# A change to a kernel

A Trainium2 kernel in raw Bass. Each change is traced through the code before it is run; then its result is given, and at the end why.

## The inputs

From the reference program:

~~~python
D_MODEL = 2048
BATCH = 1
SEQ = 512
DEPTH = 1
HEAD_DIM = 64
RWKV_WIDTH = 3 * D_MODEL // 8
POOL_WIDTH = D_MODEL // 4
SB_WIDTH = D_MODEL - RWKV_WIDTH - POOL_WIDTH
D_MIX = RWKV_WIDTH + POOL_WIDTH + SB_WIDTH
RWKV_HEADS = RWKV_WIDTH // HEAD_DIM
SB_HEADS = SB_WIDTH // HEAD_DIM
DECAY_RANK = 64
ICLR_RANK = 64
POOL_WINDOWS = (2, 4, 8, 16)
POOL_GROUPS = len(POOL_WINDOWS)
POOL_GROUP_WIDTH = POOL_WIDTH // POOL_GROUPS
SB_BLOCK = 128
RMS_EPS = 1e-6
GN_EPS = 64e-5
A_COLS = 4 * RWKV_WIDTH + DECAY_RANK + ICLR_RANK
B_COLS = 2 * POOL_WIDTH
C_COLS = 4 * SB_WIDTH
IN_COLS = A_COLS + B_COLS + C_COLS
_first_inputs = first_inputs
_narrow_inputs = first_inputs
DEPTH_2 = 2
CHUNK = 64
N_LEFT_CHUNKS = 8
BAND = (N_LEFT_CHUNKS + 1) * CHUNK
A_HEADS = 16
A_HEAD_DIM = 64
A_WIDTH = A_HEADS * A_HEAD_DIM
MAX_REL = 128
N_REL = 2 * MAX_REL + 1
S5_WIDTH = D_MODEL // 2
S5_GROUP = 16
S5_GROUPS = S5_WIDTH // S5_GROUP
S5_STATE = 64
DT_MIN = 0.001
DT_MAX = 0.1
EPS = 1e-6
def setup_inputs(seed=0):
    out = dict(first_inputs(seed))
    for name, value in second_inputs(seed + 1).items():
        if name != "x":
            out[name + "_2"] = value
    return out
def setup_inputs(seed=0):
    import zlib
    import numpy as np
    out = dict(_drawn_inputs(seed))
    spreads = {}
    factors = {'k_k': 7.946,
     'norm_even_g_2': 8.0,
     'w_in_even_2': 8.0,
     'rel_bias_2': 8.0,
     's5_lambda_re_2': 64.0,
     's5_lambda_im_2': 64.0,
     's5_log_dt_2': 64.0,
     's5_b_re_2': 64.0,
     's5_b_im_2': 64.0,
     's5_c_re_2': 64.0,
     's5_c_im_2': 64.0,
     's5_d_2': 8.0,
     'w_glu_2': 8.0,
     'b_glu_2': 30.462,
     'w_out_even_2': 8.0,
     'norm_odd_g_2': 8.0,
     'w_in_odd_2': 8.0,
     'b_forget_2': 8.0,
     'w_out_odd_2': 8.0}
    for name, (base, spread) in spreads.items():
        noise = np.random.default_rng([zlib.crc32(name.encode()), seed]).standard_normal(out[name].shape)
        drawn = base * np.exp(spread * noise) if base else spread * noise
        out[name] = __import__('jax').numpy.asarray(drawn.astype(out[name].dtype))
    for name, factor in factors.items():
        out[name] = (out[name] * factor).astype(out[name].dtype)
    return out
~~~

## The kernel

This version passes the check below. Parts that the changes do not touch are left out, as marked.

~~~python
from contextlib import ExitStack
import numpy as np
import concourse.bass as bass
from concourse import mybir
F32 = mybir.dt.float32
F32R = mybir.dt.float32r
I32 = mybir.dt.int32
ACT = mybir.ActivationFunctionType
ALU = mybir.AluOpType
AX = mybir.AxisListType
P = 128
T = 512
# ... lines 13 to 16 left out
RW_PAIRS, POOL_GROUPS, SB_PAIRS, EV_PAIRS, ODD_HEADS = 6, 4, 6, 8, 16
N_WDAD = 0
N_RWKV = 1
N_POOL = N_RWKV + 4 * RW_PAIRS
N_SB = N_POOL + 2 * POOL_GROUPS
N_OUT1 = N_SB + 4 * SB_PAIRS
N_U = N_OUT1 + KT
N_ZB = N_U + 8
N_EVEN = N_ZB + 3 * EV_PAIRS
N_GLU = N_EVEN + 2 * EV_PAIRS
# ... lines 27 to 86 left out
def slots(arena, first, count=1):
    return arena[:, first * T:(first + count) * T]
# ... lines 89 to 118 left out
def build_program(nc, stream, x, params, consts, rel_bias, lora, pool_w, s5_b, s5_c, out):
    with ExitStack() as ctx:
# ... lines 121 to 124 left out
        act_hi = sb("act_hi", [P, KT, T], F32R)
        act_lo = sb("act_lo", [P, KT, T], F32R)
# ... lines 127 to 132 left out
        arena = sb("arena", [P, 30 * T])
# ... lines 134 to 138 left out
        ps = ctx.enter_context(nc.psum_tensor("ps", [P, 8, T], F32))
# ... lines 140 to 146 left out
        pe_half = sem("pe_half")
        evac_act = sem("evac_act")
# ... lines 149 to 171 left out
        sb_const = sem("sb_const")
        sb_sq = sem("sb_sq")
# ... lines 174 to 207 left out
        def gemm(pe, n, par, free=None, act_ready=None, halves=(0, 1), outputs=1):
            for h in halves:
                if h == 0 or outputs == 2:
                    if free is not None:
                        pe.wait_ge(free[0], free[1] + (h if outputs == 2 else 0))
                bank = h if outputs == 2 else par
                slot = 2 * par + h
                pe.wait_ge(split_done, n * 2 + h + 1)
                for j in range(HK):
                    kt = j if outputs == 2 else HK * h + j
                    if act_ready is not None and (outputs == 1 or h == 0):
                        pe.wait_ge(act_ready[0], act_ready[1] + kt + 1)
                    dst = ps[:, bank, :]
                    first = kt == 0
                    last = kt == (HK - 1 if outputs == 2 else KT - 1)
                    pe.matmul(dst, w_hi[:, slot, j, :], act_hi[:, kt, :], start=first, stop=False)
                    pe.matmul(dst, w_lo[:, slot, j, :], act_hi[:, kt, :], start=False, stop=False)
                    mm = pe.matmul(dst, w_hi[:, slot, j, :], act_lo[:, kt, :], start=False,
                                   stop=last)
                mm.then_inc(pe_half, 1)
        def gemm_two(pe, n, ready, count, between=None, k0=0, k1=KT):
            if between is None and k0 == 0:
                pe.wait_ge(split_done, n * 2 + 4)
            for kt in range(k0, k1):
# ... lines 232 to 235 left out
                for tile in (n, n + 1):
                    dst, slot = ps[:, tile % 2, :], 2 * (tile % 2) + h
                    a = pe.matmul(dst, w_hi[:, slot, j, :], act_hi[:, kt, :], start=kt == 0, stop=False)
                    pe.matmul(dst, w_lo[:, slot, j, :], act_hi[:, kt, :], start=False, stop=False)
                    b = pe.matmul(dst, w_hi[:, slot, j, :], act_lo[:, kt, :], start=False, stop=kt == KT - 1)
                    if tile == n and j == HK - 1:
                        b.then_inc(pe_half, 1)
                    if tile > n and kt == KT - 1:
                        a.then_inc(pe_half, 1)
                        b.then_inc(pe_half, 1)
# ... lines 246 to 252 left out
        def mix_tile(ft):
            return mix[:, bass.ds(ft * T, T)] if not isinstance(ft, int) else mix[:, ft * T:(ft + 1) * T]
# ... lines 255 to 257 left out
        def accumulate(dve, norm, ft, j):
            dve.wait_ge(norm_sq, ft + (KT * (norm - 1) + 1))
            if isinstance(ft, int) and ft == 0:
# ... lines 261 to 267 left out
        def out_tensor(pe, layer, n0, before):
            pe.wait_ge(evac_act, before)
            gemm_two(pe, n0, mix_lo, KT * layer, k0=EARLY[layer])
            with pe.Fori(1, KT // 2) as two:
                ft = two * 2
                for j in range(2):
                    gemm(pe, ft + (n0 + j), (n0 + j) % 2, free=(evac_dve, ft + (KT * layer + j - 1)))
            norm_tensor(pe, layer + 1)
        def out_vector(dve, layer, n0):
            def pair(ft):
                for j in range(2):
                    dve.wait_ge(res_loaded[j], ft * 8 + (16 * 8 * layer + 16))
                    dve.wait_ge(pe_half, ft * 2 + (2 * (n0 + j) + 2))
                    nc.vector.tensor_tensor(mix_tile(ft + j), ps[:, (n0 + j) % 2, :], res_in[j],
                                            ALU.add).then_inc(evac_dve, 1)
                    if j or not isinstance(ft, int):
# ... lines 284 to 290 left out
        def res_store(act, ft):
            return act.dma_start(residual[bass.ds(ft, 1), :, :].rearrange("a p t -> (a p) t"), mix_tile(ft))
        def square(act, norm, ft, j):
            if not (isinstance(ft, int) and ft < 2):
                act.wait_ge(norm_acc, ft + (KT * (norm - 1) - 1))
            nc.scalar.activation(sq[j], mix_tile(ft), ACT.Square).then_inc(norm_sq, 1)
        def out_scalar(act, layer, n0):
# ... lines 298 to 301 left out
            def tile(ft, j, more=True):
                if more:
                    cast(act, ft * 2 + 2 * (n0 + j + 2), (2 * (n0 + j)) % 4)
# ... lines 305 to 308 left out
                if more:
                    cast(act, ft * 2 + (2 * (n0 + j + 2) + 1), (2 * (n0 + j) + 1) % 4)
# ... lines 311 to 322 left out
        def mix_round(act, tiles):
            for ft in tiles:
                nc.scalar.activation(act_hi[:, ft, :], mix_tile(ft), ACT.Copy).then_inc(mix_hi, 1)
        def mix_rest(pool, layer):
            for ft in range(KT):
                pool.wait_ge(mix_hi, KT * layer + ft + 1)
                nc.gpsimd.tensor_tensor(act_lo[:, ft, :], mix_tile(ft), act_hi[:, ft, :].bitcast(F32),
                                        ALU.subtract).then_inc(mix_lo, 1)
        def mix_split_scalar(act, layer):
            act.wait_ge(pe_half, 2 * (N_OUT1, N_OUT2, N_OUT3)[layer])
            with act.Fori(0, KT) as ft:
                nc.scalar.activation(act_hi[:, bass.ds(ft, 1), :].rearrange("p a t -> p (a t)"),
                                     mix_tile(ft), ACT.Copy).then_inc(mix_hi, 1)
        def mix_split_vector(dve, layer):
            with dve.Fori(0, KT) as ft:
                dve.wait_ge(mix_hi, ft + (KT * layer + 1))
                nc.vector.tensor_tensor(act_lo[:, bass.ds(ft, 1), :].rearrange("p a t -> p (a t)"),
                                        mix_tile(ft),
                                        act_hi[:, bass.ds(ft, 1), :].rearrange("p a t -> p (a t)").bitcast(F32),
                                        ALU.subtract).then_inc(mix_lo, 1)
        def norm_scalar(act, norm):
# ... lines 344 to 348 left out
            with act.Fori(0, KT // 4) as four:
                ft = four * 4
                for j in range(4):
                    act.wait_ge(norm_t, ft + (KT * (norm - 1) + j + 1))
                    nc.scalar.activation(act_hi[:, bass.ds(ft + j, 1), :].rearrange("p a t -> p (a t)"),
                                         norm_in[j], ACT.Copy).then_inc(norm_hi, 1)
        def norm_vector(dve, norm):
# ... lines 356 to 358 left out
            def scaled(ft, j):
                nc.vector.scalar_tensor_tensor(
                    out=norm_in[j], in0=mix_tile(ft + j), scalar=prm[:, bass.ds(ft + (PRM_G + KT * norm + j), 1)],
                    in1=rstd, op0=ALU.mult, op1=ALU.mult).then_inc(norm_t, 1)
            def rest(ft, j):
                dve.wait_ge(norm_hi, ft + (KT * norm + j + 1))
                hi, lo = (t[:, bass.ds(ft + j, 1), :].rearrange("p a t -> p (a t)") for t in (act_hi, act_lo))
                nc.vector.tensor_tensor(lo, norm_in[j % 4], hi.bitcast(F32), ALU.subtract).then_inc(norm_lo, 1)
# ... lines 367 to 382 left out
        def cast(act, m, s):
            if isinstance(m, int) and m < 4:
                act.wait_ge((raw_loaded, first_loaded)[m // 2][s % 2], 16)
            else:
                act.wait_ge(raw_loaded[s % 2], (m - s) * 8 + 16 * (s // 2))
            if not (isinstance(m, int) and m < 4):
# ... lines 389 to 394 stand in the diff
            body().then_inc(evac_act, 1)
            cast(act, n * 2 + 5, (2 * par + 1) % 4)
        x_in = mix[:, :].rearrange("p (b d) -> p b d", b=TB)
# ... lines 398 to 423 left out
        def load_vector(dve):
# ... lines 425 to 432 left out
            for ft in range(KT):
                dve.wait_ge(norm_hi, ft + 1)
                nc.vector.scalar_tensor_tensor(
                    out=act_lo[:, ft, :], in0=ps[:, 2 + ft % 4, :], scalar=gain(0, ft),
                    in1=act_hi[:, ft, :].bitcast(F32), op0=ALU.mult, op1=ALU.subtract).then_inc(norm_lo, 1)
# ... lines 438 to 440 left out
        def load_scalar(act):
# ... lines 442 to 444 left out
            cast(act, 0, 0)
# ... lines 446 to 452 left out
            for m in (2, 1, 3):
                cast(act, m, m)
            act.wait_ge(consts_loaded, 64)
            for ft in range(KT):
                act.wait_ge(x_turned, ft + 1)
                nc.scalar.activation(act_hi[:, ft, :], ps[:, 2 + ft % 4, :], ACT.Copy,
# ... lines 459 to 470 left out
        def pool_tensor(pe):
            for g in range(POOL_GROUPS):
                for n in range(N_POOL + 2 * g + 2, N_POOL + 2 * g + 4):
                    gemm(pe, n, n % 2, free=(evac_act, n - 1))
                if g == 0:
                    pe.wait_ge(pl_const, 32)
                pe.wait_ge(pl_d, g + 1)
                if g >= 1:
# ... lines 479 to 484 stand in the diff
            for g in range(POOL_GROUPS):
                n = N_POOL + 2 * g
                if g >= 1:
                    act.wait_ge(pl_d, g)
                taken(act, n, n % 2, lambda: nc.scalar.activation(pl_raw, ps[:, n % 2, :], ACT.Copy))
                if g >= 1:
# ... lines 491 to 497 stand in the diff
                window = 2 << g
                n = N_POOL + 2 * g
                dve.wait_ge(evac_act, n + 1)
# ... lines 501 to 512 left out
                nc.vector.tensor_tensor(pl_in, mean, pl_raw, ALU.subtract).then_inc(pl_d, 1)
                dve.wait_ge(pl_d, g + 1)
                dve.wait_ge(pl_y, g + 1)
                dve.wait_ge(evac_act, n + 2)
                nc.vector.scalar_tensor_tensor(
                    out=mix_tile(6 + g), in0=ps[:, 2, :], scalar=prm[:, PRM_POOL + g:PRM_POOL + g + 1],
# ... lines 519 to 542 left out
        class Filler:
            def __init__(self, pe, tiles, shift=0):
                self.pe, self.tiles, self.done, self.shift = pe, tiles, 0, shift
            def steps(self, count):
                for step in range(self.done, min(self.done + count, KT * len(self.tiles))):
                    (n, par), kt = self.tiles[step // KT], step % KT
                    h, j = kt // HK, kt % HK
                    if kt == 0:
                        self.pe.wait_ge(evac_act, n - (1 + self.shift))
# ... lines 552 to 554 left out
                    self.pe.matmul(dst, w_hi[:, slot, j, :], act_hi[:, kt, :], start=kt == 0, stop=False)
                    self.pe.matmul(dst, w_lo[:, slot, j, :], act_hi[:, kt, :], start=False, stop=False)
                    mm = self.pe.matmul(dst, w_hi[:, slot, j, :], act_lo[:, kt, :], start=False, stop=kt == KT - 1)
                    if j == HK - 1:
                        mm.then_inc(pe_half, 1)
                self.done += count
            def rest(self):
# ... lines 562 to 569 stand in the diff
                first = Filler(pe, [(n + 2, (N_SB + 2) % 2), (n + 3, (N_SB + 3) % 2)])
# ... lines 571 to 576 stand in the diff
                first.steps(KT - 2)
                pe.wait_ge(evac_act, n + 3)
                for b in range(TB):
                    mm = pe.transpose(ps[:, 7, b * P:(b + 1) * P], sb_v[:, b * P:(b + 1) * P], ident[:])
# ... lines 581 to 592 left out
                if not more:
                    pe.wait_ge(evac_act, N_OUT1)
                    gemm_two(pe, N_OUT1, mix_lo, 0, k0=0, k1=6)
                if isinstance(u, int) and u == 0:
# ... lines 597 to 625 left out
        def sb_scalar(act):
            A, V, S = sb_act, sb_dve, sb_pe
            def take(u, j):
                n = u * 4 + (N_SB + j)
                par = (N_SB + j) % 2
                if j < 3:
# ... lines 632 to 637 stand in the diff
                return nc.scalar.activation((sq_q, sq_k)[j], (sb_q, sb_k)[j], ACT.Square)
            def unit(u, more):
                A.start(u)
# ... lines 641 to 647 left out
                A.mark(nc.scalar.activation(sb_vt, ps[:, 7, :], ACT.Copy), "vn")
# ... lines 649 to 652 left out
                for h in range(2):
                    V.wait(act, f"n{h}", u)
                    A.mark(nc.scalar.activation(sb_l_[h], sb_spt[h], ACT.Exp), f"e{h}")
                    if h == 1:
                        V.wait(act, "vb0", u)
                        A.mark(nc.scalar.activation(sb_hi[0], sb_spt[0], ACT.Copy), "h0")
# ... lines 659 to 661 left out
                A.mark(nc.scalar.activation(sb_hi[1], sb_spt[1], ACT.Copy), "h1")
# ... lines 663 to 678 left out
            act.dma_start(sb_c, consts[:, C_SB:C_SB + T]).then_inc(sb_const, 16)
            for j in range(2):
                take(0, j)
            for j in range(2):
                square(0, j).then_inc(sb_sq, 1)
            act.wait_ge(sb_const, 16)
            nc.scalar.activation(sb_tri, sb_c[:, 2 * P:4 * P], ACT.Copy).then_inc(sb_tri_set, 1)
# ... lines 686 to 689 left out
        def sb_vector(dve):
            A, V, S = sb_act, sb_dve, sb_pe
            tt, ts, stt = nc.vector.tensor_tensor, nc.vector.tensor_scalar, nc.vector.scalar_tensor_tensor
            dve.wait_ge(sb_const, 16)
            def over(view, count):
                return view.rearrange("p (a b) -> p a b", a=1).broadcast_to([P, count, P])
            def unit(u):
# ... lines 697 to 710 left out
                for h in range(2):
# ... lines 712 to 717 left out
                    V.mark(tt(sb_lo[h], sb_spt[h], sb_hi[h].bitcast(F32), ALU.subtract), f"lo{h}")
# ... lines 719 to 724 left out
                dve.wait_ge(evac_act, u * 4 + (N_SB + 4))
                V.mark(tt(mix_tile(u + 10), ps[:, 2, :], sb_gate, ALU.mult), "mix")
# ... lines 727 to 792 left out
        def rw_col(u, j):
            return prm[:, bass.ds(u * RW_COLS + (PRM_RW + j), 1)] if not isinstance(u, int) else \
                prm[:, PRM_RW + u * RW_COLS + j:PRM_RW + u * RW_COLS + j + 1]
        def rwkv_tensor(pe):
            A, V, S = rw_act, rw_dve, rw_pe
            def unit(u, more):
# ... lines 799 to 801 left out
                def fill(count):
# ... lines 803 to 805 left out
                    for step in steps:
                        j, kt = step // KT, step % KT
                        tile, par = n + (4 + j), (N_RWKV + j) % 2
                        if kt == 0:
                            pe.wait_ge(evac_act, n + (3 + j))
# ... lines 811 to 814 left out
                        pe.matmul(dst, w_hi[:, slot, kt % HK, :], act_hi[:, kt, :], start=kt == 0, stop=False)
                        pe.matmul(dst, w_lo[:, slot, kt % HK, :], act_hi[:, kt, :], start=False, stop=False)
                        mm = pe.matmul(dst, w_hi[:, slot, kt % HK, :], act_lo[:, kt, :], start=False,
                                       stop=kt == KT - 1)
                        if kt % HK == HK - 1:
                            mm.then_inc(pe_half, 1)
# ... lines 821 to 1004 left out
        def rwkv_scalar(act):
# ... lines 1006 to 1014 left out
            def unit(u, more):
# ... lines 1016 to 1021 left out
                def evac(j):
                    if more:
                        par = (N_RWKV + j) % 2
                        act.wait_ge(pe_half, (n + j) * 2 + 2)
                        nc.scalar.activation(rw_raw[j], ps[:, par, :], ACT.Copy).then_inc(evac_act, 1)
# ... lines 1027 to 1120 left out
        def rwkv_vector(dve):
# ... lines 1122 to 1128 left out
            dve.wait_ge(evac_act, 1)
# ... lines 1130 to 1135 left out
            def shift(u, j):
# ... lines 1137 to 1142 left out
                dve.wait_ge(evac_act, u * 4 + (j + 2))
# ... lines 1144 to 1264 left out
        bias_rows = nc.dram_tensor("bias_rows", (16, 384), F32, kind="Internal").ap()
        bias_ready = sem("bias_ready")
        bias_stored = sem("bias_stored")
# ... lines 1268 to 1284 left out
        def attention_tensor(pe, at):
            A, V, S = at.act, at.dve, at.pe
            width = P // at.heads
            def unit(u, more):
# ... lines 1289 to 1293 left out
                def early(k0, k1):
                    if not more:
                        if k0 == 0:
                            pe.wait_ge(evac_act, N_OUT3 - at.shift)
                        gemm_two(pe, N_OUT3, mix_lo, KT * at.layer, k0=k0, k1=k1)
                A.wait_before(pe, u)
                pe.wait_ge(evac_act, n + (3 - at.shift))
# ... lines 1301 to 1336 left out
            for j in range(at.heads, 4):
                gemm(pe, at.n0 + j, (at.n0 + j) % 2, free=(evac_act, at.n0 + j - 1 - at.shift))
# ... lines 1339 to 1342 left out
        def attention_scalar(act, at):
            A, V, S = at.act, at.dve, at.pe
            def take(u, j):
                par = (at.n0 + j) % 2
                src = ps[:, par, :]
                def body():
                    if j == 0:
                        return nc.scalar.activation(at_q_in, src, ACT.Copy, scale=at.scale)
                    if j == 3:
                        return nc.scalar.activation(at_gate, src, ACT.Silu)
                    return nc.scalar.activation((at_q_in, at_k_in, at_v_in)[j], src, ACT.Copy)
                taken(act, u * 4 + (at.n0 + j), par, body)
            def unit(u, more):
# ... lines 1356 to 1365 left out
                A.mark(nc.scalar.activation(at_v, ps[:, 7, :], ACT.Copy), "vn")
# ... lines 1367 to 1369 left out
                for h in range(at.heads):
# ... lines 1371 to 1385 left out
                    A.mark(nc.scalar.activation(at_pt, zb, ACT.Copy), f"pt{h}")
# ... lines 1387 to 1402 left out
        def attention_vector(dve, at):
            A, V, S = at.act, at.dve, at.pe
            tt, ts = nc.vector.tensor_tensor, nc.vector.tensor_scalar
            def unit(u):
# ... lines 1407 to 1411 left out
                dve.wait_ge(evac_act, u * 4 + (at.n0 + 1 - at.shift))
                V.mark(nc.vector.tensor_copy(at_q, at_q_in), "qc")
                dve.wait_ge(evac_act, u * 4 + (at.n0 + 2 - at.shift))
                V.mark(nc.vector.tensor_copy(at_k, at_k_in), "kc")
                for h in range(at.heads):
                    S.wait(dve, f"s{h}", u)
                    dve.wait_ge(decay_loaded, u * 16 + 16)
                    for b in range(TB):
                        rows = ps[:, 2 + b, 0:(b + 1) * P]
                        V.mark(tt(rows, rows, at_decay[:, 0:(b + 1) * P], ALU.subtract), f"dc{h}_{b}")
# ... lines 1422 to 1435 left out
                dve.wait_ge(evac_act, u * 4 + (at.n0 + 4 - at.shift))
                V.mark(tt(mix_tile(u + at.tile0), ps[:, 6, :], at_gate, ALU.mult), "mix")
# ... lines 1438 to 1461 left out
        def even_tensor(pe):
            A, V, S = ev_act, ev_dve, ev_pe
            def unit(u, j, more):
                n = u * 2 + N_EVEN
                S.start(u)
                def half(tile, h):
                    if more:
                        gemm(pe, n + 2 + tile, (N_EVEN + tile) % 2, free=(evac_act, n + (tile + 1 - EV_LAST)),
# ... lines 1470 to 1483 left out
                for h in range(2):
                    V.wait(pe, f"sc{h}_3", u)
                    for kb in range(TB):
                        c = ev_block(h, 3 - kb)
                        for qb in range(kb, TB):
                            o = ev_place(h, qb) + kb * P
                            mm = pe.transpose(psf[:, c + (qb - kb) * P:c + (qb - kb + 1) * P],
# ... lines 1491 to 1496 stand in the diff
                        rows = slice(64 * h, 64 * h + 64)
                        o = ev_place(h, 3 - kb)
                        mm = pe.matmul(ps[rows, 2, kb * P:T], ev_v[:, kb * P + 64 * h:kb * P + 64 * h + 64],
# ... lines 1500 to 1506 left out
            def turn(u):
                pe.wait_ge(evac_act, u * 2 + (N_EVEN + 1 - EV_LAST))
# ... lines 1509 to 1515 left out
            with pe.Fori(1, EV_PAIRS // 2 - 1) as two:
                for j in range(2):
                    unit(two * 2 + j, j, True)
            unit(EV_PAIRS - 2, 0, True)
            unit(EV_PAIRS - 1, 1, False)
        def even_scalar(act):
            A, V, S = ev_act, ev_dve, ev_pe
# ... lines 1523 to 1528 stand in the diff
                    act.dma_start(dst, kept_qk[bass.ds(u * 2 + e, 1), :, :].rearrange(
                        "a p t -> (a p) t")).then_inc(qk_loaded[j], 16)
            def unit(u, j, more):
# ... lines 1532 to 1534 left out
                for h in range(2):
                    for b in EV_ORDER:
                        V.wait(act, f"mx{h}_{b or 2}", u)
                        c, o, w = ev_block(h, b), ev_place(h, b), (b + 1) * P
                        A.mark(nc.scalar.activation(ev_p[:, o:o + w], psf[:, c:c + w], ACT.Exp,
                                                    bias=ev_st[:, h, 0, b:b + 1],
# ... lines 1541 to 1546 stand in the diff
                                                psf[:, (2 + 3 * h) * T:(2 + 3 * h) * T + ZW], ACT.Copy), f"pt{h}")
                if more:
                    S.wait(act, "pv", u)
                    values(u + 1)
# ... lines 1551 to 1553 left out
            def values(u):
                act.wait_ge(ev_turned, u + 1)
                nc.scalar.activation(ev_v, ps[:, 7, :], ACT.Copy).then_inc(ev_copied, 1)
# ... lines 1557 to 1564 left out
            with act.Fori(1, EV_PAIRS // 2 - 1) as two:
                for j in range(2):
                    unit(two * 2 + j, j, True)
            unit(EV_PAIRS - 2, 0, True)
            unit(EV_PAIRS - 1, 1, False)
        def even_vector(dve):
            A, V, S = ev_act, ev_dve, ev_pe
            tt, ts = nc.vector.tensor_tensor, nc.vector.tensor_scalar
            def unit(u):
# ... lines 1574 to 1587 left out
                for h in range(2):
                    A.wait(dve, f"e{h}_3", u)
                    V.mark(nc.vector.reciprocal(ev_st[:, h, 2, :], ev_st[:, h, 1, :]), f"rec{h}")
                    V.wait(dve, f"rec{h}", u)
                    for b in range(TB):
# ... lines 1593 to 1598 stand in the diff
                V.finish()
            unit(0)
            unit(1)
            with dve.Fori(1, EV_PAIRS // 2 - 1) as two:
                for j in range(2):
                    unit(two * 2 + j)
# ... lines 1605 to 1613 stand in the diff
            act.dma_start(at_flip, consts[:, C_FLIP:C_FLIP + P]).then_inc(bias_loaded, 16)
        def bias_tensor(pe):
            pe.wait_ge(bias_loaded, 32)
            for j in range(8):
                if j >= 4:
                    pe.wait_ge(bias_copied, j - 3)
                pe.matmul(ps[:, 2 + j % 4, :], at_flip, slots(arena, 18 + j), start=True,
# ... lines 1621 to 1632 stand in the diff
            dve.wait_ge(bias_copied, 8)
            nc.vector.memset(at_bias[0:64, :, 192:256], NEG).then_inc(bias_masked, 1)
            dve.wait_ge(bias_masked, 1)
# ... lines 1636 to 1640 left out
        def forget_scalar(act):
            act.dma_start(at_cmask, consts[:, C_ODD:C_ODD + P]).then_inc(at_const, 16)
            par = N_F % 2
            cast(act, N_F * 2 + 4, (2 * par) % 4)
            act.wait_ge(pe_half, N_F * 2 + 2)
            nc.scalar.activation(fg_t[0], ps[0:FR, par, :], ACT.Identity,
                                 bias=prm[0:FR, PRM_BF:PRM_BF + 1]).then_inc(evac_act, 1)
            cast(act, N_F * 2 + 5, (2 * par + 1) % 4)
# ... lines 1649 to 1654 left out
        def forget_vector(dve):
            dve.wait_ge(at_const, 16)
            dve.wait_ge(evac_act, N_F + 1 - odd.shift)
# ... lines 1658 to 1661 left out
            nc.vector.scalar_tensor_tensor(out=fg_t[2], in0=fg_t[1], scalar=2.0, in1=fg_t[0], op0=ALU.mult,
                                           op1=ALU.subtract).then_inc(fg.sem, 1)
            fg.wait(dve, "l", 0)
            nc.vector.tensor_tensor(fg_t[1], fg_t[1], fg_t[2], ALU.subtract).then_inc(fg.sem, 1)
# ... lines 1666 to 1689 left out
        s5_state = [mix_tile(0), mix_tile(1)]
        s5_m = [mix_tile(k) for k in (2, 3, 6, 7)]
# ... lines 1692 to 1708 left out
        kept_qk = nc.dram_tensor("kept_qk", (2 * EV_PAIRS, P, T), F32, kind="Internal").ap()
# ... lines 1710 to 1716 left out
        def s5_tensor(pe):
# ... lines 1718 to 1768 left out
            def tile(i, par, more=True):
# ... lines 1770 to 1773 left out
                states_in(i, not (isinstance(i, int) and i == 0))
                fill.steps(27)
                direct(i, not (isinstance(i, int) and i == 0))
# ... lines 1777 to 1782 left out
            for n in range(N_U + 2, N_U + S5_TILES):
                if n == N_U + 6:
                    form(0, 0)
                gemm(pe, n, n % 2, free=(evac_act, n - 17))
# ... lines 1787 to 1791 left out
            for n in (N_EVEN, N_EVEN + 1):
                gemm(pe, n, n % 2, free=(evac_act, n - 17))
        def s5_scalar(act):
# ... lines 1795 to 1800 left out
            def take_u(j):
                n = N_U + j
                taken(act, n, n % 2, lambda: nc.scalar.activation(mix_tile(8 + j), ps[:, n % 2, :], ACT.Copy))
            def copy_in(i, later):
                if later:
                    S.wait(act, "direct", i - 1)
                nc.scalar.activation(s5_in.rearrange("p (j m) -> p j m", j=S5_J), chunked(mix_tile(i + 8)),
                                     ACT.Copy).then_inc(s5_copy, 1)
            def matrices(i):
                M.start(i)
                F.wait(act, "turn", i)
                M.mark(nc.scalar.activation(s5_bt.rearrange("p (k w) -> p k w", k=4), ps[:, 2:6, 2 * P:4 * P],
                                            ACT.Copy), "bt")
                F.wait(act, "form", i)
                for k in range(4):
                    rows = slice(32 * k, 32 * k + 32)
                    M.mark(nc.scalar.activation(
                        s5_kd[rows, :, rows], ps[rows, 7, 0:S5_J * 32].rearrange("p (d w) -> p d w", d=S5_J),
                        ACT.Copy), f"kd{k}")
                M.finish()
            def tables(i, par):
                A.start(i)
                if not (isinstance(i, int) and i < 2):
# ... lines 1824 to 1826 left out
                if not (isinstance(i, int) and i == 0):
# ... lines 1828 to 1833 left out
            def gelu(i):
                nc.scalar.activation(mix_tile(i + 8), mix_tile(i + 8), ACT.Gelu_apprx_tanh).then_inc(s5_gelu, 1)
            def spill(i, j, par):
                place, kept, bank = mix_tile(4 + par), spilled[par], (N_ZB + par) % 2
                first = isinstance(i, int) and 3 * i + j < 2
# ... lines 1839 to 1844 left out
                else:
                    taken(act, n, bank, lambda: nc.scalar.activation(place, ps[:, bank, :], ACT.Copy,
                                                                     scale=0.125 if j == 1 else 1.0))
                    to = kept_qk[bass.ds(i * 2 + (j - 1), 1), :, :]
                act.wait_ge(evac_act, n - 15)
# ... lines 1850 to 1882 left out
                for j in (1, 2):
                    tile(two * 2 + j, True, j % 2)
            tile(S5_TILES - 1, True, 1, False)
# ... lines 1886 to 1891 stand in the diff
            ph, tmp = (view.rearrange("p (q m) -> p q m", q=4) for view in (s5_ph, s5_tmp))
            time = s5_time.rearrange("p (a m) -> p a m", a=1).broadcast_to([P, 4, S5_M])
            def tables(i):
# ... lines 1895 to 1902 left out
                then(ts(tmp, tmp, ROUND, None, ALU.subtract), "rs")
# ... lines 1904 to 1906 left out
                then(tt(ph, ph, tmp, ALU.subtract), "ph")
# ... lines 1908 to 1923 left out
        def s5_vector(dve):
# ... lines 1925 to 1928 left out
            def exp(dst, src):
# ... lines 1930 to 1932 left out
                pre.then(ts(k, k, ROUND, 128.0, ALU.subtract, ALU.min))
# ... lines 1934 to 1947 left out
            pre.then(ts(s5_k, s5_k, ROUND, None, ALU.subtract))
# ... lines 1949 to 1955 left out
            pre.then(tt(s5_fh, s5_fl, s5_w3, ALU.subtract))
            pre.then(tt(s5_fh, s5_fl, s5_fh, ALU.subtract))
            pre.then(tt(s5_fl, s5_w3, s5_fh, ALU.subtract))
# ... lines 1959 to 1971 left out
            pre.then(ts(s5_are, pr[1], 1.0, None, ALU.subtract))
# ... lines 1973 to 1978 left out
            pre.then(tt(s5_w1, s5_w1, s5_w2, ALU.subtract))
            pre.then(tt(s5_ci, s5_w1, s5_den, ALU.mult))
            def square(dst, src):
# ... lines 1982 to 1984 left out
                pre.then(tt(pr[dst], s5_w1, s5_w2, ALU.subtract))
            square(2, 1)
            square(4, 2)
            for dst, a, b, op in ((pr[3], pr[1], pi[1], ALU.subtract), (pi[3], pi[1], pr[1], ALU.add)):
# ... lines 1989 to 1999 left out
            pre.done(tt(br, s5_t[0], s5_t[1], ALU.subtract))
# ... lines 2001 to 2007 left out
            def four(view, i):
                return view[:, 4 * i:4 * i + 4] if isinstance(i, int) else view[:, bass.ds(i * 4, 4)]
            def make(i, par):
                K.start(i)
                if not (isinstance(i, int) and i == 0):
                    F.wait(dve, "form", i - 1)
                if not (isinstance(i, int) and i < 2):
                    S.wait(dve, "y", i - 2)
                def powers(e, count):
                    view = s5_pw[e][:, 0:count, 4 * i:4 * i + 4] if isinstance(i, int) else \
                        s5_pw[e][:, 0:count, bass.ds(i * 4, 4)]
                    return view.rearrange("p j (q a) -> p j q a", a=1).broadcast_to([P, count, 4, 16])
                def side(view, count):
                    view = view[:, 64 * i:64 * i + 64] if isinstance(i, int) else view[:, bass.ds(i * 64, 64)]
                    return view.rearrange("p (a q c) -> p a q c", a=1, c=16).broadcast_to([P, count, 4, 16])
                def products(name, view, other, count, dst):
# ... lines 2024 to 2026 left out
                    elif not (isinstance(i, int) and i == 0):
# ... lines 2028 to 2031 left out
                    for e, (a, b, op) in enumerate(((m[0], m[1], ALU.subtract if name == "b" else ALU.add),
                                                    (m[3], m[2], ALU.add if name == "b" else ALU.subtract))):
# ... lines 2034 to 2040 left out
            def rotate(i, par, later):
# ... lines 2042 to 2056 left out
                V.mark(tt(t[2], t[2], t[3], ALU.subtract), "vi")
# ... lines 2058 to 2073 left out
                V.mark(tt(x[0], t[0], t[1], ALU.subtract), "sr")
# ... lines 2075 to 2077 left out
            def output(i):
                S.wait(dve, "y", i)
                u = chunked(mix_tile(i + 8))
                d = prm[:, PRM_SD + i:PRM_SD + i + 1] if isinstance(i, int) else prm[:, bass.ds(i + PRM_SD, 1)]
                stt(out=u, in0=u, scalar=d, in1=ps[:, 6, :].rearrange("p (j m) -> p j m", j=S5_J), op0=ALU.mult,
                    op1=ALU.add).then_inc(s5_out, 1)
            def tile(i, par, more=True):
                rotate(i, par, not (isinstance(i, int) and i == 0))
# ... lines 2086 to 2096 left out
        glu_hi = sem("glu_hi")
        glu_lo = sem("glu_lo")
        glu_mul = sem("glu_mul")
# ... lines 2100 to 2115 stand in the diff
                    cast(act, n * 2 + 4, (2 * n) % 4)
                act.wait_ge(pe_half, n * 2 + h + 1)
                if o >= 2:
                    act.wait_ge(glu_mul, o - 1)
                nc.scalar.activation(glu_sg[h], ps[:, h, :], ACT.Sigmoid,
                                     bias=prm[:, PRM_BGLU + o:PRM_BGLU + o + 1]).then_inc(evac_act, 1)
                if h == 1:
# ... lines 2123 to 2132 stand in the diff
                                        ALU.mult).then_inc(glu_sgm, 1)
                dve.wait_ge(glu_sgm, o + 1)
                nc.vector.tensor_tensor(mix_tile(8 + o), glu_sg[o % 2], glu_gate[o],
# ... lines 2136 to 2147 left out
        def result_scalar(act):
            for ft in range(KT):
                act.wait_ge(out_turned, ft + 1)
                nc.scalar.activation(out_nat[:, :, ft * P:(ft + 1) * P], blocks(ps[:, 2 + ft % 2, :]),
                                     ACT.Copy).then_inc(out_copied, 1)
# ... lines 2153 to 2159 left out
        def _(pool):
# ... lines 2161 to 2163 left out
            def rest(m, s, turn=None):
                pool.wait_ge(cast_done, m + 1 if turn is None else turn + 1)
                src = first_raw if isinstance(m, int) and m in (2, 3) else raw
                nc.gpsimd.tensor_tensor(w_lo[:, s, :, :], src[:, s % 2, :, :],
                                        w_hi[:, s, :, :].bitcast(F32), ALU.subtract).then_inc(split_done, 1)
# ... lines 2169 to 2182 left out
            rests(2 * (N_EVEN + 2), 2 * (N_F + 2))
# ... lines 2184 to 2187 left out
        def _(pe):
# ... lines 2189 to 2204 left out
            out_tensor(pe, 1, N_OUT2, GLU_TAKEN + 8)
# ... lines 2206 to 2213 left out
        def _(act):
            load_scalar(act)
            taken(act, N_WDAD, 0, lambda: nc.scalar.activation(slots(arena, 29), ps[:, 0, :], ACT.Copy))
# ... lines 2217 to 2279 left out
def weight_stream(i):
# ... lines 2281 to 2287 left out
    tiles += [weight_tile(w2, c + P * p) for p in range(EV_PAIRS) for c in (5120, 0, 1024)]
    tiles += [weight_tile(w2, c + P * p) for p in range(EV_PAIRS) for c in (2048, 4096)]
# ... lines 2290 to 2302 left out
    rows = [tiles(i[k].reshape(-1)) for k in ("norm_g", "norm_even_g_2", "norm_odd_g_2", "final_norm_g_2")]
# ... lines 2304 to 2334 left out
~~~

## The check

Each version is built for the chip and then run in the instruction-level simulator with its race detector on. The run must end, and the outputs must be finite and agree with the reference within bounds. A version can fail by a data race, a semaphore race, a deadlock, NaN or inf, wrong values, a read of memory that it has not written, or a refusal by the build. The simulator fills memory that was never written with NaN and refuses most reads of bytes that still belong to an earlier tile.

## Change 1, to the kernel above

~~~diff
--- before.py
+++ after.py
@@ -389,6 +389,12 @@
                 act.wait_ge(pe_half, m - 3)
             src = first_raw if isinstance(m, int) and m in (2, 3) else raw
             nc.scalar.activation(w_hi[:, s, :, :], src[:, s % 2, :, :], ACT.Copy).then_inc(cast_done, 1)
+        def casts_ahead(act, n):
+            for i in range(4):
+                cast(act, n * 2 + 4 + i, (2 * n + i) % 4)
+        def evacuated(act, n, body):
+            act.wait_ge(pe_half, n * 2 + 2)
+            body().then_inc(evac_act, 1)
         def taken(act, n, par, body):
             cast(act, n * 2 + 4, (2 * par) % 4)
             act.wait_ge(pe_half, n * 2 + 2)
@@ -479,6 +485,7 @@
                     pe.wait_ge(pl_mix, g)
                 pe.matmul(ps[:, 2, :], pl_w[:, g, :], pl_in, start=True, stop=True).then_inc(pl_y, 1)
         def pool_scalar(act):
+            act.dma_start(slots(arena, 28)[0:16, 0:257], rel_bias).then_inc(bias_ready, 16)
             act.dma_start(pl_w, pool_w.rearrange("g c d -> c g d")).then_inc(pl_const, 16)
             act.dma_start(slots(arena, 3)[:, 0:POOL_GROUPS * 16],
                           consts[:, C_INV:C_INV + POOL_GROUPS * 16]).then_inc(pl_const, 16)
@@ -491,7 +498,17 @@
                     act.wait_ge(pl_mix, g)
                 n += 1
                 taken(act, n, n % 2, lambda: nc.scalar.activation(pl_gate, ps[:, n % 2, :], ACT.Silu))
+            act.wait_ge(bias_ready, 18)
+            act.dma_start(bias_rows, slots(arena, 27)[0:16, 0:384]).then_inc(bias_stored, 16)
+            act.wait_ge(bias_stored, 16)
+            casts_ahead(act, N_SB)
         def pool_vector(dve):
+            rows, rel = slots(arena, 27)[0:16, 0:384], slots(arena, 28)[0:16, 0:257]
+            dve.wait_ge(bias_ready, 16)
+            nc.vector.memset(rows, 0.0).then_inc(bias_ready, 1)
+            dve.wait_ge(bias_ready, 17)
+            nc.vector.tensor_scalar(rows[:, 127:383], rel[:, 256:0:-1], rel[:, 256:257], None,
+                                    ALU.subtract).then_inc(bias_ready, 1)
             order = Order(dve, pl_dve)
             dve.wait_ge(pl_const, 32)
             for g in range(POOL_GROUPS):
@@ -562,8 +579,6 @@
                 self.steps(KT * len(self.tiles) - self.done)
         def sb_tensor(pe):
             A, V, S = sb_act, sb_dve, sb_pe
-            pe.wait_ge(sb_const, 16)
-            pe.wait_ge(sb_sq, 2)
             def unit(u, more):
                 n = u * 4 + N_SB
                 S.start(u)
@@ -571,6 +586,8 @@
                 after = Filler(pe, [(n + 4, N_SB % 2), (n + 5, (N_SB + 1) % 2)] if more else [])
                 heads = [(h, slice(64 * h, 64 * h + 64)) for h in range(2)]
                 first.steps(4)
+                if isinstance(u, int) and u == 0:
+                    pe.wait_ge(sb_sq, 2)
                 A.wait_before(pe, u)
                 S.mark(pe.matmul(ps[:, 5, :], head_ones[:], sq_q, start=True, stop=True), "sumq")
                 S.mark(pe.matmul(ps[:, 6, :], head_ones[:], sq_k, start=True, stop=True), "sumk")
@@ -632,6 +649,9 @@
                     dst, fn = (sb_q, sb_k, sb_v)[j], ACT.Copy
                 else:
                     dst, fn = sb_gate, ACT.Silu
+                if isinstance(u, int) and u == 0 and j < 2:
+                    evacuated(act, n, lambda: nc.scalar.activation(dst, ps[:, par, :], fn))
+                    return
                 taken(act, n, par, lambda: nc.scalar.activation(dst, ps[:, par, :], fn))
             def square(u, j):
                 act.wait_ge(evac_act, u * 4 + (N_SB + j + 1))
@@ -1491,6 +1511,9 @@
                                               ev_p[:, o:o + P], ident[:])
                     S.mark(mm, f"tp{h}")
                 half(1, 0)
+                if not more:
+                    pe.wait_ge(evac_act, GLU_TAKEN)
+                    gemm(pe, N_GLU, N_GLU % 2, outputs=2, act_ready=(glu_lo, 0))
                 A.wait(pe, "pt1", u)
                 for kb in range(TB):
                     for h in range(2):
@@ -1523,6 +1546,9 @@
             def take(u, j):
                 par = (N_EVEN + j) % 2
                 dst, fn = ((ev_v_in, ACT.Copy), (ev_gate, ACT.Silu))[j]
+                if isinstance(u, int) and u == 0:
+                    evacuated(act, N_EVEN + j, lambda: nc.scalar.activation(dst, ps[:, par, :], fn))
+                    return
                 taken(act, u * 2 + (N_EVEN + j), par, lambda: nc.scalar.activation(dst, ps[:, par, :], fn))
             def load_qk(u, j):
                 for dst, e in ((ev_q[j], 0), (ev_k[j], 1)):
@@ -1541,6 +1567,10 @@
                                                     accum_out=ev_st[:, h, 1, b:b + 1]), f"e{h}_{b}")
                 if more:
                     take(u + 1, 0)
+                else:
+                    act.wait_ge(pe_half, 2 * N_GLU)
+                    for i in range(8):
+                        nc.scalar.activation(act_hi[:, i, :], mix_tile(8 + i), ACT.Copy).then_inc(glu_hi, 1)
                 for h in range(2):
                     S.wait(act, f"tp{h}", u)
                     A.mark(nc.scalar.activation(ev_pt[:, h * ZW:(h + 1) * ZW],
@@ -1593,6 +1623,11 @@
                         o, w = ev_place(h, b), (b + 1) * P
                         V.mark(ts(ev_p[:, o:o + w], ev_p[:, o:o + w], ev_st[:, h, 2, b:b + 1], None, ALU.mult),
                                f"sc{h}_{b}")
+                if isinstance(u, int) and u == EV_PAIRS - 1:
+                    for j in range(8):
+                        dve.wait_ge(glu_hi, j + 1)
+                        nc.vector.tensor_tensor(act_lo[:, j, :], mix_tile(8 + j), act_hi[:, j, :].bitcast(F32),
+                                                ALU.subtract).then_inc(glu_lo, 1)
                 S.wait(dve, "pv", u)
                 dve.wait_ge(evac_act, u * 2 + (N_EVEN + 2 - EV_LAST))
                 V.mark(tt(mix_tile(u), ps[:, 2, :], ev_gate, ALU.mult), "mix")
@@ -1605,9 +1640,6 @@
             unit(EV_PAIRS - 2)
             unit(EV_PAIRS - 1)
         def bias_scalar(act):
-            act.dma_start(slots(arena, 28)[0:16, 0:257], rel_bias).then_inc(bias_ready, 16)
-            act.wait_ge(bias_ready, 18)
-            act.dma_start(bias_rows, slots(arena, 27)[0:16, 0:384]).then_inc(bias_stored, 16)
             act.wait_ge(bias_stored, 16)
             act.dma_start(at_bias, bass.AP(bias_rows.tensor, 0, [[1, P], [384, 16], [1, 256]])).then_inc(
                 bias_loaded, 16)
@@ -1621,12 +1653,6 @@
                           stop=True).then_inc(bias_flipped, 1)
             pe.wait_ge(bias_copied, 8)
         def bias_vector(dve):
-            rows, rel = slots(arena, 27)[0:16, 0:384], slots(arena, 28)[0:16, 0:257]
-            dve.wait_ge(bias_ready, 16)
-            nc.vector.memset(rows, 0.0).then_inc(bias_ready, 1)
-            dve.wait_ge(bias_ready, 17)
-            nc.vector.tensor_scalar(rows[:, 127:383], rel[:, 256:0:-1], rel[:, 256:257], None,
-                                    ALU.subtract).then_inc(bias_ready, 1)
             for j in range(8):
                 dve.wait_ge(bias_flipped, j + 1)
                 nc.vector.tensor_copy(slots(arena, 18 + j), ps[:, 2 + j % 4, :]).then_inc(bias_copied, 1)
@@ -1886,6 +1912,7 @@
             spill(S5_TILES - 1, 2, 1)
             act.wait_ge(s5_out, S5_TILES)
             gelu(S5_TILES - 1)
+            casts_ahead(act, N_EVEN)
         def s5_gpsimd(pool, rests):
             tt, ts = nc.gpsimd.tensor_tensor, nc.gpsimd.tensor_scalar
             A, G = s5_tab, s5_pool
@@ -2100,16 +2127,12 @@
         glu_mix = sem("glu_mix")
         GLU_TAKEN = N_GLU - 16
         def glu_tensor(pe):
-            pe.wait_ge(evac_act, GLU_TAKEN)
-            for j in range(4):
+            for j in range(1, 4):
                 n = N_GLU + j
-                gemm(pe, n, n % 2, free=(evac_act, GLU_TAKEN + max(0, 2 * j - 1)), outputs=2,
-                     act_ready=(glu_lo, 0) if j == 0 else None)
+                gemm(pe, n, n % 2, free=(evac_act, GLU_TAKEN + 2 * j - 1), outputs=2)
         def glu_scalar(act):
             act.dma_start(slots(arena, 0, 8).rearrange("p (j t) -> p j t", j=8),
                           gates.rearrange("j p t -> p j t")).then_inc(gate_loaded, 16)
-            for j in range(8):
-                nc.scalar.activation(act_hi[:, j, :], mix_tile(8 + j), ACT.Copy).then_inc(glu_hi, 1)
             for o in range(8):
                 n, h = N_GLU + o // 2, o % 2
                 if h == 0:
@@ -2123,10 +2146,6 @@
                     cast(act, n * 2 + 5, (2 * n + 1) % 4)
         def glu_vector(dve):
             dve.wait_ge(gate_loaded, 16)
-            for j in range(8):
-                dve.wait_ge(glu_hi, j + 1)
-                nc.vector.tensor_tensor(act_lo[:, j, :], mix_tile(8 + j), act_hi[:, j, :].bitcast(F32),
-                                        ALU.subtract).then_inc(glu_lo, 1)
             for o in range(8):
                 dve.wait_ge(evac_act, GLU_TAKEN + o + 1)
                 nc.vector.tensor_tensor(glu_sg[o % 2], glu_sg[o % 2], mix_tile(8 + o),
~~~

### Trace

1. Hunks in order.
- `casts_ahead` and `evacuated` are new: four casts into w slots (2n+i)%4, and an evacuation without casts.
- `pool_scalar` head: DMA of `rel_bias` into arena slot 28, `bias_ready` +16.
- `pool_scalar` tail: waits `bias_ready` 18, stores slot 27 to `bias_rows`, waits `bias_stored` 16, calls `casts_ahead(act, N_SB)`.
- `pool_vector` head: memset and reversed subtract on slots 27 and 28.
- `sb_tensor`: drops the waits on `sb_const` and `sb_sq`; `sb_sq` 2 returns after `first.steps(4)` for u = 0.
- `sb_scalar.take`: u = 0, j < 2 uses `evacuated`.
- `even_tensor`: the last unit runs GLU tile 0 (banks 0, 1; `act_ready` on `glu_lo`).
- `even_scalar`: `take(0, j)` uses `evacuated`; the last unit writes `act_hi[0..7]`, `glu_hi`.
- `even_vector`: unit 7 writes `act_lo[0..7]`, `glu_lo`.
- `bias_scalar`, `bias_vector`: the moved lines leave.
- `s5_scalar` tail: `casts_ahead(act, N_EVEN)`.
- `glu_*`: the moved parts leave; `glu_tensor` loops j = 1..3.

2. Constants. N_POOL = 25, N_SB = 33, N_OUT1 = 57, N_U = 73 (KT = 16), N_ZB = 81, N_EVEN = 105, N_GLU = 121. GLU_TAKEN = 105.

3. `casts_ahead` slots for N_SB. m = 70, 71, 72, 73 with s = (66+i)%4 = 2, 3, 0, 1. The replaced calls gave `cast(n*2+4, (2*par)%4)`: tile 33 (par 1) m 70 s 2, m 71 s 3; tile 34 (par 0) m 72 s 0, m 73 s 1. Same list, same order, and tile 35 then starts at m = 74, so no cast is missed or repeated.

4. Could those casts wait on work that needs the later evacuations? `act.wait_ge(pe_half, m - 3)` asks 67, 68, 69, 70; 70 is the second half of tile 34. In `pool_tensor`, g = 3 issues tiles 33 and 34 with `free=(evac_act, n - 1)`: 32 and 33. The last pool tile is 32, taken in the g = 3 trip of `pool_scalar`, so `evac_act` is 33 before the casts. Tile 34 needs no evacuation of 33, since it uses bank 0 and 33 uses bank 1. No cycle.

5. The same for N_EVEN. m = 214..217, s = 2, 3, 0, 1; waits `pe_half` 211..214. Tiles 105 and 106 run at the end of `s5_tensor` with `free=(evac_act, n - 17)`, 88 and 89. The 16 tiles of the first output go through `evac_dve`, so tile t's evacuation brings `evac_act` to t - 15; tile 104 gives 89, spilled before `casts_ahead`. The chain runs forward only. The first later `taken` is tile 107 with m = 218, so the sequence continues.

6. Bias semaphore. Can wait 16, 17 or 18 be met by another mix? The DMA adds 16; the memset adds 1 after waiting 16; the subtract adds 1 after waiting 17. Each value has one history. `pool_vector` does this before its own pool waits, and `pool_scalar` waits 18 only after its taken tiles, so neither side holds the other. `bias_rows` and the semaphores are made in the body before the engine blocks call these functions, so the closures resolve. The later `act.wait_ge(bias_stored, 16)` still orders the DRAM read.

7. Are slots 27 and 28 free at pool time? The printed pool lines name slot 3 only; RWKV's and the pool's arena maps are left out, as is the end of `rwkv_scalar`. No printed line shows a clash. On the far side, the scalar queue waits `bias_stored` 16 before any sb work. Slot 28's only reader, the subtract, finished at 18. Nothing visible collides; the RWKV tail stays as residual risk.

8. Removing `bias_ready` 18 from `bias_scalar` also removes a proof that the vector engine had reached `bias_vector` before `at_bias` was loaded. The order of calls is left out. If bias follows s5, `act.wait_ge(s5_out, S5_TILES)` supplies that proof: `output` waits PE's "y", and its increment counts every vector output tile. That placement fits `casts_ahead` standing at the end of s5.

9. `sb_tensor`. `first.steps(4)` writes bank 1 for tile 35; the Filler waits `evac_act` n - 1 = 34, meaning tile 33 has left bank 1. The scalar engine may still read bank 0 for tile 34, a different bank, as the Trainium skill's PSUM page requires. Tile 35's weights are m = 70, 71, already cast. `sb_sq` 2 precedes the matmuls on `sq_q` and `sq_k`. For `sb_const`, a visible consumer is the scalar copy into `sb_tri`, which waits itself and signals `sb_tri_set`; PE's wait for that falls in left-out lines. No printed PE line reads `sb_c`.

10. GLU moved into unit 7: is `act_hi[0..7]` free? `act.wait_ge(pe_half, 2 * N_GLU)` is 242, both halves of tiles 0..120. Tile 120 is issued in unit 6 (n = 117, n + 2 + 1). `gemm` puts the increment on the half's last matmul, and the TensorE page says matmuls complete in program order, so every reader of `act_hi` and `act_lo` has ended. Vector's write to `act_lo[j]` follows `glu_hi` j+1, hence the same wait. `mix_tile(8 + j)` holds gelu output; even units write tiles 0..7.

11. Cycle through unit 7. PE: transposes marked "tp", then gemm waiting `glu_lo` 1..8. Vector: "sc" first, then `glu_hi`, then `glu_lo`, then "pv". Scalar: e1_3, then `glu_hi`, then S.wait "tp". PE's "tp" needs "sc", which needs scalar's exps, already issued. The gemm needs vector's new lines, which need scalar's new lines, which need only 242. Scalar then does pt0 and pt1, PE runs pv, vector finishes. It closes without a cycle.

12. Banks and slots of that gemm. It writes banks 0 and 1. `pe.wait_ge(evac_act, GLU_TAKEN)` = 105 is tile 120 taken, and 119 before it. Score blocks visible begin at banks 2 and 5. Slots 2 and 3 hold m = 242, 243, cast during tile 119. `split_done` 243 and 244 follow from Pool's rests. Omitting `free` loses only a wait on GLU_TAKEN + 1 for h = 1, unneeded for bank 1. For j = 1, 105 + 1 and 105 + 2 are the evacuations of banks 0 and 1: unchanged numbers.

13. One route of an implied order vanished: the first Sigmoid into `glu_sg[0]` used to follow vector's unit 7 "mix" through pe_half 243, which needed `glu_lo` after it. Now 243 comes before PE reads `ev_pt` and `ev_v` for pv, and so before vector's unit 7 "mix". If `glu_sg` shared those bytes, this would be a race unless another wait orders them. The definitions of `glu_sg` and the ev buffers are left out, so this cannot be closed. The gates DMA into slots 0 to 7, however, already started at that point before the change without the route through `glu_lo`.

14. `if not more` is reached only by `unit(EV_PAIRS - 1, 1, False)`, and the vector test meets int 7 from `unit(EV_PAIRS - 1)`. Eight `glu_hi` and eight `glu_lo` increments occur once. The moved operands keep engines and shapes.

15. Weighing. Cast order, semaphore counts, banks and the unit 7 chain all hold in printed lines. What remains open is memory overlap: slots 27 and 28 after RWKV, and `glu_sg` against the ev buffers. The riskiest new access is the early overwrite of `act_hi[0..7]`, closed by `act.wait_ge(pe_half, 2 * N_GLU)`. The forecast is a pass, with a data race as the likeliest failure.

Verdict before the run: it passes the check (chance of passing: 73 in 100).

### Result

The version passed the check. It also gave the right result on a Trainium2 chip.

## Why change 1 passed

A near version deadlocked:

~~~text
DeadlockException: Deadlock detected!
simulate(): machine quiescent with 6 timeline(s) still parked — deadlock:
  Core 0: PE waits for ACT, ACT waits for PE.
  The program has branches, so an instruction said to be still to come may never run.
  Core 0: PE is stuck at I-8960 (EventSemaphore, just before kernel.py:223): evac_act (Sem107) is 105 and must be >= 106. ACT I-12703 (Activation, kernel.py:2142) would add 1, but comes 4 instructions after I-12698, where ACT is stuck; 20 more instructions would add to it.
[cut]
~~~

From that version to this one:

~~~diff
--- before.py
+++ after.py
@@ -1513,5 +1513,6 @@
                 half(1, 0)
                 if not more:
-                    gemm(pe, N_GLU, N_GLU % 2, free=(evac_act, GLU_TAKEN), outputs=2, act_ready=(glu_lo, 0))
+                    pe.wait_ge(evac_act, GLU_TAKEN)
+                    gemm(pe, N_GLU, N_GLU % 2, outputs=2, act_ready=(glu_lo, 0))
                 A.wait(pe, "pt1", u)
                 for kb in range(TB):
~~~

The riskiest place is GLU tile 0, which now runs inside the last even unit, ahead of the pv matmuls. `gemm` with `outputs=2` waits `free[1] + h`, so `free=(evac_act, GLU_TAKEN)` asks 105 for bank 0 and 106 for bank 1.

For the even tiles, tile t's evacuation brings `evac_act` to t - 15. At 105, tile 119 has left bank 1 and tile 120 has left bank 0. Both banks are free, and `pe.wait_ge(evac_act, GLU_TAKEN)` is enough for both halves.

The near version kept `free`. Its message shows PE needing 106 while `evac_act` is 105. The next increment is ACT I-12703, by its place the first Sigmoid in `glu_scalar`, and ACT is stuck ahead of it at I-12698, waiting for PE. That wait is not named. The first half had been issued, so it is likely a left-out wait at the end of the even unit for PE work after the gemm.

The old `glu_tensor` also asked 106 for j = 0, safely: it ran after the even phase, so the Sigmoid could follow the first half.

The rule comes from the code and the message: an engine must not wait for an increment that lies behind another engine's wait on the first engine's later work.

The trace in hindsight. Steps 11 and 12 decided it. Step 11 finds no cycle through unit 7, and step 12 reads 105 as covering both banks. Step 12 calls the 106 wait "unneeded for bank 1", which is right, but does not see that keeping it would hang the kernel.

Steps 7, 8, 9 and 13 rested on left-out lines: slots 27 and 28, the bias order, PE's `sb_tri_set` wait, and `glu_sg` against the ev buffers. The pass under the race detector shows no fault from these in that run. The near message adds to step 13 that a wait on PE stands before the first Sigmoid, though it does not name it.

To carry over. When a `gemm` call moves ahead of other work on its engine, recompute each half's wait value (`free[1] + h` here) and find the instruction that supplies it. If that instruction sits behind a wait on the work just overtaken, the kernel hangs.
